# A change to a kernel

A Trainium2 kernel in raw Bass. Each change is traced through the code before it is run; then its result is given, and at the end why.

## The inputs

From the reference program:

~~~python
D_MODEL = 1024
BATCH = 1
SEQ = 256
DEPTH = 2
GRID_W = 64
CTX_LEN = 256
N_MIXERS = 2
EXPAND = 2
D_INNER = EXPAND * D_MODEL
HG_HEAD_DIM = 128
HG_HEADS = D_INNER // HG_HEAD_DIM
HG_CHUNK = 32
N_HG_LAYERS = (DEPTH + 1) // 2
MLA_NOPE_DIM = 128
MLA_ROPE_DIM = 64
MLA_V_DIM = 128
MLA_HEADS = D_INNER // MLA_V_DIM
MLA_Q_RANK = D_MODEL // 4
MLA_KV_RANK = D_MODEL // 8
MLA_SCALE = (MLA_NOPE_DIM + MLA_ROPE_DIM) ** -0.5
N_MLA_LAYERS = DEPTH // 2
ROPE_THETA = 10000.0
ROPE_AXIS_DIM = MLA_ROPE_DIM // 2
Q_BLOCK = 128
NORM_EPS = 1e-6
N_Q_HEADS = 8
N_KV_HEADS = 2
HEAD_DIM = 64
Q_PER_KV = N_Q_HEADS // N_KV_HEADS
ATTN_WIDTH = N_Q_HEADS * HEAD_DIM
KV_WIDTH = N_KV_HEADS * HEAD_DIM
WINDOW = 128
BLOCK = 128
ROPE_BASE = 10000.0
POOL_GROUPS = 4
POOL_GROUP_DIM = 64
POOL_WIDTH = POOL_GROUPS * POOL_GROUP_DIM
POOL_WINDOWS = (2, 4, 8, 16)
FOURIER_GROUPS = 4
FOURIER_GROUP_DIM = 64
FOURIER_WIDTH = FOURIER_GROUPS * FOURIER_GROUP_DIM
N_BRANCHES = 3
D_FF = 2816
def setup_inputs(seed=0):
    out = dict(first_inputs(seed))
    for name, value in second_inputs(seed + 1).items():
        if name != "x":
            out[name + "_2"] = value
    return out
def setup_inputs(seed=0):
    import zlib
    import numpy as np
    out = dict(_drawn_inputs(seed))
    spreads = {}
    factors = {'mla_qa_norm': 2.774,
     'ctx_2': 4.292,
     'norm_mix_2': 8.0,
     'norm_ffn_2': 8.0,
     'attn_sink_2': 8.0,
     'pool_scale_2': 8.0}
    for name, (base, spread) in spreads.items():
        noise = np.random.default_rng([zlib.crc32(name.encode()), seed]).standard_normal(out[name].shape)
        drawn = base * np.exp(spread * noise) if base else spread * noise
        out[name] = __import__('jax').numpy.asarray(drawn.astype(out[name].dtype))
    for name, factor in factors.items():
        out[name] = (out[name] * factor).astype(out[name].dtype)
    return out
~~~

## The kernel

This version passes the check below. Parts that the changes do not touch are left out, as marked.

~~~python
import concourse.bass as bass
from concourse import mybir
from contextlib import ExitStack, contextmanager
import numpy as np
D = 1024
KT = D // 128
CTX = 256
LAT = 256
T = CTX + LAT
NG = T // 128
EPS = 1e-6
HG_HEADS = 16
# ... lines 13 to 17 left out
QB_W = 192
# ... lines 19 to 23 left out
FT = D_FF // 128
# ... lines 25 to 31 left out
def raised(n):
    return n + 1
class Steps:
    def __init__(self, eng, sem):
        self.eng, self.sem, self.n = eng, sem, 0
    def mark(self, ins):
        self.n = self.n + 1
        ins.then_inc(self.sem, 1)
    def settle(self):
        self.eng.wait_ge(self.sem, self.n)
    def link(self, ins):
        self.mark(ins)
        self.settle()
    @contextmanager
    def loop(self, first, end, per):
        base = self.n
        with self.eng.Fori(first, end) as i:
            self.n = base + (i - first) * per
            yield i
            if self.max_of(self.n) != base + (end - 1 - first) * per + per:
                raise ValueError(f"a turn links {self.max_of(self.n) - base - (end - 1 - first) * per} steps")
        self.n = base + (end - first) * per
# ... lines 54 to 60 left out
        self.stages, self.count, self.loads = {}, 0, [0] * len(loaded)
# ... lines 62 to 68 left out
        self.stages[name] = dict(slots=slots, words=words, turns=turns, parts=parts, first=self.count, first_slot=first_slot, at=at,
                                 loads=self.loads[first_slot:first_slot + slots], need=need, total=total, turned=turned)
# ... lines 71 to 80 left out
    def wait_loaded(self, eng, name, j, turn):
        s = self.stages[name]
        eng.wait_ge(self.loaded[s["first_slot"] + j], s["loads"][j] + 16 * s["parts"][j] * (turn + 1))
# ... lines 84 to 104 left out
def build(nc, w, const, out):
    F32, I32 = mybir.dt.float32, mybir.dt.int32
    ALU, ACT, AX = mybir.AluOpType, mybir.ActivationFunctionType, mybir.AxisListType.X
    V, S, PE = nc.vector, nc.scalar, nc.tensor
    ctx = ExitStack()
    with ctx:
        def sb(name, words, dt=F32):
            return ctx.enter_context(nc.sbuf_tensor(name, [128, words], dt))[:, :]
        def sem(name):
            return ctx.enter_context(nc.semaphore(name))
        ps = ctx.enter_context(nc.psum_tensor("ps", [128, 8, 512], F32))[:, :, :]
        STAT = 7
        def view(ap, *dims, at=0):
            return bass.AP(ap.tensor, ap.offset + at, [list(ap.ap[0])] + [list(d) for d in dims])
# ... lines 119 to 121 left out
        hT = sb("hT", KT * T).rearrange("p (k t) -> p k t", k=KT)
# ... lines 123 to 136 left out
        root = sb("root", T)
        sink = sb("sink", 16)
        ARENA = 29100
        arena = sb("arena", ARENA)
# ... lines 141 to 148 left out
        at = Place()
# ... lines 150 to 152 left out
        at = Place()
# ... lines 154 to 175 left out
        at = Place()
# ... lines 177 to 190 left out
        mla_end = at.at
        y_sq = arena[:, 8192:12288].rearrange("p (k t) -> p k t", k=8)
        z_sq = Pm.rearrange("p b t -> p (b t)").rearrange("p (k t) -> p k t", k=8)
        at = Place()
# ... lines 195 to 205 stand in the diff
        nsink = at(16)
        fcs = at(2 * T).rearrange("p (b t) -> p b t", b=2)
        b_tables = at.at
        if mla_end > b_tables:
# ... lines 210 to 212 left out
        amask = at(256).rearrange("p (g t) -> p g t", g=2)
        poolm = at(2 * 4 * 256).rearrange("p (s g t) -> p s g t", s=2, g=4)
        dftm = at(2 * 512).rearrange("p (s t) -> p s t", s=2)
        dftc = at(256).rearrange("p (a t) -> p a t", a=2)
# ... lines 217 to 224 stand in the diff
        hid = at(FT * T).rearrange("p (f t) -> p f t", f=FT)
        acc = at(4 * T).rearrange("p (b t) -> p b t", b=4)
        sgf = at(2 * T).rearrange("p (b t) -> p b t", b=2)
        C_up = [at(2 * T).rearrange("p (m t) -> p m t", m=2)]
        if at.at > b_tables:
            raise ValueError("the tables would be lost")
        at = Place(up_free)
# ... lines 232 to 234 left out
        P1_up = root
        o_out = acc.rearrange("p b t -> p (b t)").rearrange("p (g d) -> p g d", g=2)
        loaded = [sem(f"slot{j}_loaded") for j in range(6)]
        strips_used = sem("strips_used")
        x_loaded, ctx2_loaded, vec_loaded, tab_loaded, msk_loaded = sem("x_loaded"), sem("ctx2_loaded"), sem("vec_loaded"), sem("tab_loaded"), sem("msk_loaded")
        dve_step, act_step, pool_step = sem("dve_step"), sem("act_step"), sem("pool_step")
        vec_turned, vec_ready, x_turned, x_copied = sem("vec_turned"), sem("vec_ready"), sem("x_turned"), sem("x_copied")
        rows_kept, mod_turned, coef_ready = sem("rows_kept"), sem("mod_turned"), sem("coef_ready")
        mod_loaded, mod_used = sem("mod_loaded"), sem("mod_used")
        ada1_loaded, ada1_summed = [sem(f"ada1_loaded{j}") for j in range(4)], sem("ada1_summed")
        sig_c, sil_ready = sem("sig_c"), sem("sil_ready")
        mod_ready = sem("mod_ready")
        quarters_summed, quarters_kept = sem("quarters_summed"), sem("quarters_kept")
        squared, stat_summed, root_ready, normed, h_ready = (
            sem("squared"), sem("stat_summed"), sem("root_ready"), sem("normed"), sem("h_ready"))
        proj_full, act_freed, dve_freed, sig_ready = sem("proj_full"), sem("act_freed"), sem("dve_freed"), sem("sig_ready")
        kc_ready = sem("kc_ready")
        unpacked, moved, lv_full, lv_free, merged = (
            sem("unpacked"), sem("moved"), sem("lv_full"), sem("lv_free"), sem("merged"))
        kt_full, kt_free, st_full, st_ready, o_full, o_squared, ms_full, rt_ready, o_ready = (
            sem("kt_full"), sem("kt_free"), sem("st_full"), sem("st_ready"), sem("o_full"), sem("o_squared"),
            sem("ms_full"), sem("rt_ready"), sem("o_ready"))
        y_kept, x_added, half_full = sem("y_kept"), sem("x_added"), sem("half_full")
        mp_full, mp_act_kept, mp_dve_kept, rot_full, z_signed, z_kept = (
            sem("mp_full"), sem("mp_act_kept"), sem("mp_dve_kept"), sem("rot_full"), sem("z_signed"), sem("z_kept"))
        s_full, s_max, s_exp, p_ready, pt_full, pt_kept, pv_full, pv_kept = (
            sem("s_full"), sem("s_max"), sem("s_exp"), sem("p_ready"), sem("pt_full"), sem("pt_kept"), sem("pv_full"),
            sem("pv_kept"))
# ... lines 263 to 268 stand in the diff
            sem("sums_ready"), sem("first_sums_ready"), sem("turned_ready"), sem("p1_kept"), sem("c_ready"))
        one_full, two_full, five_full, six_full, seven_full = (
            sem("one_full"), sem("two_full"), sem("five_full"), sem("six_full"), sem("seven_full"))
        one_kept, two_kept, five_kept, seven_kept = sem("one_kept"), sem("two_kept"), sem("five_kept"), sem("seven_kept")
        s3_ready, s2_ready, s4_ready, t_ready, u_ready, whole_ready = (
            sem("s3_ready"), sem("s2_ready"), sem("s4_ready"), sem("t_ready"), sem("u_ready"), sem("whole_ready"))
        x_saved, x_back = sem("x_saved"), sem("x_back")
        tap_ready, conv_ready, sf_ready, hid_ready = sem("tap_ready"), sem("conv_ready"), sem("sf_ready"), sem("hid_ready")
        o_turned, out_kept, out_copied, out_stored = sem("o_turned"), sem("out_kept"), sem("out_copied"), sem("out_stored")
        ring = Ring(ring_mem, loaded, strips_used)
# ... lines 279 to 285 left out
        for l in range(2):
            ring.stage(f"in{l}", 5, 2048, 1, [1, 4, 4, 1, 1])
            ring.stage(f"merge{l}", 4, 2048, 4, [1, 1, 1, 4])
# ... lines 289 to 306 left out
        STATS = {"hg_post_a": (4, 0), "mla_pre_a": (5, 0), "hg_post_b": (6, 0), "mla_pre_b": (7, 0),
                 "mix0_a": (0, 0), "mla_post": (6, 0), "mix0_b": (7, 0), "ffn0_a": (0, 0), "ffn0_b": (7, 0), "mix1_a": (4, 0), "mix1_b": (6, 0), "ffn1_a": (0, 0), "ffn1_b": (7, 0),
                 "final_a": (4, 0), "final_b": (5, 0)}
        def stat(name, n):
            bank, col = STATS.get(name, (STAT, 0))
# ... lines 312 to 317 left out
        def norm_scalar(act, name, src, sq, n, between=lambda: None, at=0):
# ... lines 319 to 337 left out
        def whole_tensor(pe, name, n, at=0):
# ... lines 339 to 348 left out
        def norm_vector(dve, st, name, n, at=0):
# ... lines 350 to 353 left out
        def normed_vector(name, src, c0, c1, at=0):
# ... lines 355 to 417 left out
        ada1_mem = arena[:, ada1_at:ada1_at + 8192].rearrange("p (k n) -> p k n", k=8)
# ... lines 419 to 422 left out
        masks_i = masks.bitcast(I32).rearrange("p (l t) -> p l t", l=LEVELS)
        block = ctx.enter_context(nc.Block())
        wk = {n: w[n].rearrange("l (k p) n -> l p k n", p=128) for n in
              ("ada_w", "hg_w_in", "hg_w_out", "mla_w_in", "mla_w_qb", "mla_w_kvb", "mla_w_out", "w_mod_2", "w_in_2",
# ... lines 427 to 432 stand in the diff
            sp.dma_start(x_in[:, 0:2, :], w["ctx"][0].rearrange("(g p) d -> p g d", p=128)).then_inc(x_loaded, 16)
            sp.dma_start(x_in[:, 2:4, :], w["x"][0].rearrange("(g p) d -> p g d", p=128)).then_inc(x_loaded, 16)
            for rows, src in VSRC[1::2]:
                tile_, r0, r1 = rows
                sp.dma_start(v_in[tile_][r0:r1, :], src).then_inc(vec_loaded, 16)
            ring.fill(sp, "ada0", lambda j, t: [(strip("ada0", j, 2), wk["ada_w"][0][:, 2 * j:2 * j + 2, 0:1024])])
            for j in range(4):
                sp.dma_start(ada1_mem[:, 2 * j:2 * j + 2, :], wk["ada_w"][0][:, 2 * j:2 * j + 2, 1024:2048]).then_inc(ada1_loaded[j], 16)
            hg_first = ring.stages["hg_in"]["first"]
            def strip_load(i, j):
                order = HG_FIRST if isinstance(i, int) and i == 0 else HG_ORDER
                sp.dma_start(strip("hg_in", j, 8), wk["hg_w_in"][0][:, :, bass.ds(i * 256 + order[j] * 2048, 256)]
                             ).then_inc(loaded[j], 16)
            def mod_load(i, h):
                name, l, group = mod_tiles(i, h // 2)
                k0 = h % 2 * 4
                sp.dma_start(mod_mem, wk[name][l][:, k0:k0 + 4, bass.ds(group * MOD_COLS, MOD_COLS)]).then_inc(mod_loaded, 16)
            for j in range(4):
                sp.wait_ge(strips_used, ring.stages["hg_in"]["need"][j])
# ... lines 452 to 485 left out
            ring.fill(sp, "mla_z", lambda j, t: [(strip("mla_z", j, 8), mw[:, :, bass.ds(t * 1024 + j * 256 + 448, 256)])])
            def mla_b(j, t):
# ... lines 488 to 491 left out
                for k in range(2):
                    src = wk["mla_w_qb"][0][:, k, bass.ds(pair * (2 * QB_W), 2 * QB_W)].rearrange("p (h c) -> p h c", h=2)
                    out_ += [(nope[:, k], src[:, :, 0:128]), (rope[:, k], src[:, :, 128:192])]
                return out_ + [(ring.slot("mla_b", j)[:, 768:1280], wk["mla_w_kvb"][0][:, 0, bass.ds(pair * (2 * KVB_W), 2 * KVB_W)])]
            ring.fill(sp, "mla_b", mla_b)
            ring.fill(sp, "mla_out", lambda j, t: [(strip("mla_out", j, 16), wk["mla_w_out"][0][:, :, bass.ds(t * 512 + j * 128, 128)])])
            for l in range(2):
                def w_in(j, t):
                    s = strip(f"in{l}", j, 8)
                    if j not in (1, 2):
                        return [(s, wk["w_in_2"][l][:, :, j * 256:j * 256 + 256])]
                    s = s.rearrange("p k (n h c) -> p k n h c", n=2, h=2)
                    return [(s[:, :, n, h, :], wk["w_in_2"][l][:, :, 256 + h * 256 + j * 128 - 128 + n * 64:][:, :, 0:64])
                            for n in range(2) for h in range(2)]
# ... lines 506 to 512 stand in the diff
                    return [(s[0:64, 0:4, :], a[0][:, :, cols]), (s[64:128, 0:4, :], a[1][:, :, cols]),
                            (s[:, 4:6, :], wk["w_br_pool_2"][l][:, :, cols]), (s[:, 6:8, :], wk["w_br_four_2"][l][:, :, cols])]
                ring.fill(sp, f"merge{l}", merge)
                ring.fill(sp, f"out{l}", lambda j, t: [(strip(f"out{l}", j, 8), wk["w_out_2"][l][:, :, j * 256:j * 256 + 256])])
                ring.fill(sp, f"up{l}", lambda j, f: [
                    (strip(f"up{l}", j, 8)[:, :, 0:128], wk["w_up_2"][l][:, :, f * 128:f * 128 + 128]),
                    (strip(f"up{l}", j, 8)[:, :, 128:256], wk["w_up_2"][l][:, :, f * 128 + D_FF:f * 128 + D_FF + 128])])
                ring.fill(sp, f"down{l}", lambda j, t: [(strip(f"down{l}", j, FT), wk["w_down_2"][l][:, :, bass.ds(t * 512 + j * 128, 128)])])
# ... lines 521 to 527 left out
        def strip_used(mm):
            mm.then_inc(strips_used, 1)
# ... lines 530 to 532 left out
        def ada_group_tensor(pe, t):
            for j in range(4):
                if t == 0:
                    ring.wait_loaded(pe, "ada0", j, 0)
                    wj = strip("ada0", j, 2)
                else:
                    pe.wait_ge(ada1_loaded[j], 16)
                    wj = ada1_mem[:, 2 * j:2 * j + 2, :]
# ... lines 541 to 566 left out
        def hg_parts(j):
            wj = strip("hg_in", j, 8)
            return wj[:, 0:4, 0:128], wj[:, 4:8, 0:128], wj[:, 0:4, 128:256], wj[:, 4:8, 128:256]
        def hg_seven_tensor(pe, i, idx):
            j, second = divmod(idx, 2)
            a11, a12, a21, a22 = hg_parts(j)
            one, six = ps[:, 0, 0:256], ps[:, 0, 256:512]
            five, seven = ps[:, 1, 0:256], ps[:, 1, 256:512]
            def product(dst, left, right):
                for k in range(4):
                    mm = PE.matmul(dst, left[:, k, :], right[:, k, :], start=k == 0, stop=k == 3)
                return mm
# ... lines 579 to 603 left out
        def hg_project_tensor(pe, i, idx):
# ... lines 605 to 618 left out
            bank = ps[:, idx % 2, :]
            wj = strip("hg_in", j, 8)
# ... lines 621 to 644 left out
        LV = (3, 4)
        KTB = (2, 5)
        STB = (3, 4, 2)
        OB = (6, 7)
        MSB = (5, 3)
        CHAIN = ((1, 0, 3), (0, 1, 2))
        def hg_scores_tensor(pe, i, term):
# ... lines 652 to 657 left out
            for b in range(2):
                if term:
                    pe.wait_ge(lv_free, i * 16 + 2 * term + b - 1)
                for u in range(4 * b, 4 * b + 4):
                    dst = ps[:, LV[b], (u % 4) * 128:(u % 4) * 128 + 128]
# ... lines 663 to 766 left out
        def wait_strip(eng, name, j, t):
            s = ring.stages[name]
            eng.wait_ge(strips_used, t * s["slots"] + (s["first"] + j + 1))
# ... lines 770 to 917 left out
        def in_tensor(pe, l):
            b = base(l)
            c0 = CTX * l
# ... lines 921 to 923 left out
            wj = strip(name, 0, 8)
# ... lines 925 to 1008 left out
        def attend_tensor(pe, l, between):
# ... lines 1010 to 1025 left out
            for u, (j, g) in enumerate(units):
# ... lines 1027 to 1031 left out
                for h2 in range(2):
                    if u:
                        pe.wait_ge(*((pt_kept, raised(b["unit"] + u)) if h2 == 0 else (k_turned, b["kt"] + u)))
                    for n in range(4):
                        dst = n if g else n % 2 * 2 + n // 2
# ... lines 1037 to 1049 left out
        def branches_tensor(pe, l):
# ... lines 1051 to 1060 left out
            def second(ct):
                for i, s in enumerate(seqs):
                    n = ct * len(seqs) + i
                    pe.wait_ge(br_dve_kept, b["brd"] + (n + 1 if n < 2 else n + 3))
                    dst = ps[:, (7, 4)[ct], s * 256:s * 256 + 256]
                    PE.matmul(dst, dftc[:, 0, :], fcs[:, n % 2, 0:256], start=True, stop=False)
                    PE.matmul(dst, dftc[:, 1, :], fcs[:, n % 2, 256:512], start=False, stop=True).then_inc(br_full, 1)
            second(0)
            for gp in range(2):
# ... lines 1070 to 1115 stand in the diff
                    wj = strip(name, j, 8)
                    for m in range(2):
                        for k in range(8):
                            if part == "_b" and j == 1 and m == 0 and k == 4:
                                whole_tensor(pe, f"ffn{l}_a", hi - lo)
                            if part == "_a" and j == 0 and m == 0:
                                pe.wait_ge(y_ready, raised(8 * l + k + 1))
                            mm = PE.matmul(ps[:, (0 if part == "_a" else 4) + j, m * (hi - lo):(m + 1) * (hi - lo)],
                                           wj[:, k, m * 128:m * 128 + 128], yT[:, k, c0 + lo:c0 + hi], start=k == 0, stop=k == 7)
# ... lines 1125 to 1127 left out
                    strip_used(mm)
                    if j == 0:
                        ffn_norm_tensor(pe, l, "_a")
        def ffn_norm_tensor(pe, l, part):
            _, lo, hi = halves(l)["_a_b".index(part) // 2]
            pe.wait_ge(x_added, x_part(l, "out", part, 1 if part == "_a" else 7))
            quarters_tensor(pe, f"ffn{l}{part}", lambda k: hT[:, k, lo:hi], hi - lo)
        def up_region(f, name, hw):
            bank, part = {"P1": (0, 0), "P6": (0, 1), "P2": (1, 0), "P7": (1, 1), "P4": (2, 0), "P5": (2, 1), "P3": (3, 0)}[name]
            return ps[:, f % 2 * 4 + bank, part * hw:part * hw + hw]
        def up_halves(l):
            (_, a0, a1), (_, b0, b1) = halves(l)
            c0 = CTX * l
            return slice(c0 + a0, c0 + a1), slice(c0 + b0, c0 + b1), a1 - a0
        def up_tensor(pe, l):
            name = f"up{l}"
            a, b, hw = up_halves(l)
            def product(f, which, left, right, ready=None):
                for k in range(4):
                    if ready:
                        ready(k)
                    mm = PE.matmul(up_region(f, which, hw), left[:, k, :], right[:, k, 0:hw], start=k == 0, stop=k == 3)
                return mm
            def plain(f, between=lambda: None):
# ... lines 1152 to 1155 left out
                wj = strip(name, j, 8)
# ... lines 1157 to 1162 left out
            def summed(f):
                wj = strip(name, (f + 2) % 4, 8)
                sums = S_up[:, f % 2]
# ... lines 1166 to 1199 left out
        def down_tensor(pe, l):
            n = T - CTX * l
            name = f"down{l}"
            for j in range(4):
                ring.wait_loaded(pe, name, j, 0)
                wj = strip(name, j, FT)
# ... lines 1206 to 1213 left out
            for part, lo, hi in halves(l):
                for j in range(4):
# ... lines 1216 to 1218 left out
                    wj = strip(name, j, FT)
# ... lines 1220 to 1244 left out
        def _(pe):
# ... lines 1246 to 1255 left out
            for n, rows in enumerate(VROWS):
                bank, col = (6, at_) if n < 5 else (4, 0)
# ... lines 1258 to 1410 left out
        def post_scalar(act, name, first, sq, lo):
            def src(k):
# ... lines 1413 to 1415 left out
        def hg_close_scalar(act):
# ... lines 1417 to 1419 left out
            for h in range(2):
# ... lines 1421 to 1429 left out
                def src(k):
# ... lines 1431 to 1434 left out
        def mla_close_scalar(act):
# ... lines 1436 to 1447 left out
            def src(k):
# ... lines 1449 to 1489 left out
        def in_scalar(act, l):
            b = base(l)
            c0 = CTX * l
# ... lines 1493 to 1500 left out
        def attend_scalar(act, l):
            b = base(l)
            units = att_units(l)
            def exps(u):
# ... lines 1505 to 1509 left out
                for c in range(n):
                    h2, k0 = c * nk // T, c * nk % T
# ... lines 1512 to 1518 left out
            for u, (j, g) in enumerate(units):
# ... lines 1520 to 1524 left out
                S.activation(PTb[:, 0, :], ps[:, 6, :], ACT.Copy).then_inc(pt_kept, 1)
                if u % 2 == 0:
                    act.wait_ge(pt_full, b["ptf"] + 2 * u + 2)
                    S.activation(PTb[:, 1, :], ps[:, 1, :], ACT.Copy).then_inc(k_turned, 1)
# ... lines 1529 to 1531 left out
        def branches_scalar(act, l):
            b = base(l)
            ns = 2 - l
            def four(ct):
                act.wait_ge(br_full, b["br"] + (3 * ns + 2 if ct == 0 else 4 * ns + 4))
                S.activation(brT[:, 6 + ct, l * 256:T], ps[:, (7, 4)[ct], l * 256:T], ACT.Copy).then_inc(br_act_kept, 1)
            four(0)
            for gp in range(2):
                act.wait_ge(br_full, b["br"] + 3 * ns + 2 + gp + 1)
                S.activation(brT[:, 4 + gp, l * 256:T], ps[:, (3, 6)[gp], l * 256:T], ACT.Identity,
                             scale=vecs[:, PSC + 2 * l + gp:PSC + 2 * l + gp + 1]).then_inc(br_act_kept, 1)
# ... lines 1543 to 1554 stand in the diff
        def up_scalar(act, l):
            n = T - CTX * l
            def gate(f):
                act.wait_ge(conv_ready, FT * l + f + 1)
                S.activation(sgf[:, f % 2, 0:n], acc[:, f % 2 * 2 + 1, 0:n], ACT.Sigmoid).then_inc(sf_ready, 1)
            for f in range(FT):
                act.wait_ge(strips_used, ring.stages[f"up{l}"]["first"] + f + 1)
                S.activation(P1_up[:, 0:n // 2], up_region(f, "P1", n // 2), ACT.Copy).then_inc(p1_kept, 1)
                act.wait_ge(c_ready, FT * l + f + 1)
                if f >= 2:
                    act.wait_ge(hid_ready, raised(FT * l + f - 1))
# ... lines 1566 to 1572 left out
        def _(act):
# ... lines 1574 to 1633 left out
            def x_ready(l, name, part, cols):
                def src(k):
# ... lines 1636 to 1638 left out
            for l in range(2):
                c0 = CTX * l
# ... lines 1641 to 1661 left out
        def hg_unpack_vector(dve, st, i):
            first = isinstance(i, int) and i == 0
# ... lines 1664 to 1673 left out
        def hg_scores_vector(dve, st, i, term):
            src = [ps[:, LV[b], :].rearrange("p (u t) -> p u t", u=4) for b in range(2)]
            dst = [A_w[:, 4 * b:4 * b + 4, :] for b in range(2)]
# ... lines 1677 to 1695 left out
        def hg_states_vector(dve, st, i):
            for s in range(3):
                dve.wait_ge(st_full, i * 3 + s + 1)
                for hd in range(2):
                    for d in range(2):
                        src = ps[:, STB[s], (hd * 2 + d) * 128:(hd * 2 + d) * 128 + 128]
                        dst = St[:, d, hd, s, :]
                        if s == 0:
                            ins = V.tensor_copy(dst, src)
                        else:
                            tot = Tw[:, d * PC + (hd * 4 + CHAIN[d][s]) * 128:][:, 0:1]
                            ins = V.scalar_tensor_tensor(dst, St[:, d, hd, s - 1, :], tot, src, ALU.mult, ALU.add)
# ... lines 1708 to 1780 left out
        def hg_mods_vector(dve, i, s_):
            name, l, group = mod_tiles(i, s_)
            dst, bias = mod_target(name, l)
# ... lines 1784 to 1887 left out
        def attend_vector(dve, st, l):
            b = base(l)
            units = att_units(l)
            for u, (j, g) in enumerate(units):
# ... lines 1892 to 1895 left out
                for c in range(n):
                    x = view(sc, (1, nk), at=(u % 2) * 2 * T + c * nk)
                    ins = V.tensor_scalar(x, x, stb[:, u % 2, 4, c:c + 1], None, ALU.mult)
                ins.then_inc(p_ready, 1)
                if u + 2 < len(units):
                    att_top_vector(dve, st, l, u + 2)
                if u % 2:
                    dve.wait_ge(pt_full, b["ptf"] + 2 * u + 2)
                    dve.wait_ge(pv_full, b["pv"] + u)
                    V.tensor_copy(PTb[:, 1, :], ps[:, 1, :]).then_inc(k_turned, 1)
        def branches_vector(dve, l):
            b = base(l)
            ns = 2 - l
            def spectra(n):
# ... lines 1910 to 1912 left out
                V.tensor_copy(fcs[:, n % 2, :], ps[:, 2 + n, :]).then_inc(br_dve_kept, 1)
            for n in range(2):
                spectra(n)
            for gp in range(2):
                dve.wait_ge(br_full, b["br"] + 2 * ns + gp + 1)
# ... lines 1918 to 1937 stand in the diff
        def out_vector(dve, l, part):
            c0 = CTX * l
            h, lo, hi = [(h, lo, hi) for h, (p, lo, hi) in enumerate(halves(l)) if p == part][0]
            for k in range(8):
# ... lines 1942 to 1947 left out
                add_gated(k, ps[:, 4 * h + k // 2, k % 2 * w_:k % 2 * w_ + w_], c0 + lo, mod_b[l][:, 16 + k, c:c + 1]).then_inc(x_added, 1)
        def up_turned_vector(dve, st, l):
            a, b, hw = up_halves(l)
            dve.wait_ge(h_ready, h_end[f"ffn{l}_b"])
            V.tensor_tensor(T_up[:, 0, :, 0:hw], hT[:, 4:8, b], hT[:, 0:4, b], ALU.subtract).then_inc(turned_ready, 1)
            V.tensor_tensor(hT[:, 0:4, b], hT[:, 0:4, b], hT[:, 0:4, a], ALU.subtract).then_inc(turned_ready, 1)
            dve.wait_ge(turned_ready, 4 * l + 2)
            V.tensor_tensor(T_up[:, 1, :, 0:hw], hT[:, 4:8, b], hT[:, 0:4, b], ALU.subtract).then_inc(turned_ready, 1)
            dve.wait_ge(turned_ready, 4 * l + 3)
            V.tensor_tensor(T_up[:, 2, :, 0:hw], hT[:, 4:8, a], T_up[:, 1, :, 0:hw], ALU.subtract).then_inc(turned_ready, 1)
        def up_parts(l, f):
            wj = strip(f"up{l}", (f + 2) % 4, 8)
            return wj[:, 0:4, 0:128], wj[:, 4:8, 0:128], wj[:, 0:4, 128:256], wj[:, 4:8, 128:256]
        def up_vector(dve, st, l):
            n, ns = T - CTX * l, 2 - l
            hw = n // 2
            def gather(f):
                P = lambda which: up_region(f, which, hw)
                U = lambda i: U_up[:, i, 0:hw]
                C = C_up[f % 2]
                dve.wait_ge(strips_used, ring.stages[f"up{l}"]["first"] + f + 1)
                dve.wait_ge(p1_kept, FT * l + f + 1)
                if f >= 2:
                    dve.wait_ge(tap_ready, 2 * (FT * l + f - 1))
                st.mark(V.tensor_tensor(U(0), P1_up[:, 0:hw], P("P6"), ALU.add))
                V.tensor_tensor(C[:, 0, 0:hw], P1_up[:, 0:hw], P("P2"), ALU.add)
                st.settle()
                st.mark(V.tensor_tensor(U(1), U(0), P("P7"), ALU.add))
                st.mark(V.tensor_tensor(U(2), U(0), P("P5"), ALU.add))
                st.settle()
                V.tensor_tensor(C[:, 1, 0:n].rearrange("p (s t) -> p s t", s=2), view(U(1), (0, 2), (1, hw)),
                                ps[:, f % 2 * 4 + 2, 0:n].rearrange("p (s t) -> p s t", s=2), ALU.add)
                V.tensor_tensor(C[:, 0, hw:n], U(2), P("P3"), ALU.add).then_inc(c_ready, 1)
            def conv(f):
                dve.wait_ge(tap_ready, 2 * (FT * l + f + 1))
                dve.wait_ge(c_ready, FT * l + f + 1)
                for k, (d0, s0) in ((0, (1, 0)), (2, (0, 1))):
                    for part in range(2):
                        dst = view(acc, (256, ns), (1, 255), at=(f % 2 * 2 + part) * T + d0)
                        src = C_up[f % 2][:, part, 0:n].rearrange("p (s t) -> p s t", s=ns)[:, :, s0:s0 + 255]
                        ins = V.scalar_tensor_tensor(dst, src, tap(l, k, f, part), dst, ALU.mult, ALU.add)
# ... lines 1989 to 1997 left out
            def first_sums(f):
                a11, _, a21, a22 = up_parts(l, f)
                sums = S_up[:, f % 2]
# ... lines 2001 to 2013 left out
        def down_first_vector(dve, l):
            for j in range(4):
                wait_strip(dve, f"down{l}", j, 0)
                for c in range(l, 2):
                    ins = add_gated(j, ps[:, j, (c - l) * 256:(c - l) * 256 + 256], c * 256, mod_b[l][:, 40 + j, c:c + 1])
                ins.then_inc(x_added, 1)
        def down_vector(dve, l, part):
            c0 = CTX * l
# ... lines 2022 to 2030 left out
        def _(dve):
# ... lines 2032 to 2122 left out
            dve.wait_ge(x_added, 24)
            normed_vector("mix0_b", lambda k: xT[:, k, CTX:T], CTX, T, at=CTX)
            for l in range(2):
# ... lines 2126 to 2131 stand in the diff
                modulate_coef(st, mod_b[l][:, 32:40, :], vecs[:, FFN + 8 * l:FFN + 8 * l + 8])
                for part, lo, hi in halves(l):
                    out_vector(dve, l, part)
                    norm_vector(dve, st, f"ffn{l}{part}", hi - lo, at=lo)
                    normed_vector(f"ffn{l}{part}", lambda k: xT[:, k, c0 + lo:c0 + hi], c0 + lo, c0 + hi, at=lo)
# ... lines 2137 to 2142 left out
                for c, (part, lo, hi) in enumerate(halves(l)):
# ... lines 2144 to 2160 left out
        def _(pool):
# ... lines 2162 to 2164 left out
            with pool.Fori(1, PAIRS) as i:
                for j in range(4):
                    a11, a12, _, _ = hg_parts(j)
                    pool.wait_ge(s3_ready, nth(i, j))
                    pool.wait_ge(one_kept, nth(i, j))
                    nc.gpsimd.tensor_tensor(a11, S1_hg, a11, ALU.subtract).then_inc(s2_ready, 1)
                    pool.wait_ge(two_kept, nth(i, j))
                    pool.wait_ge(s2_ready, nth(i, j))
                    nc.gpsimd.tensor_tensor(a12, a12, a11, ALU.subtract).then_inc(s4_ready, 1)
                move_pool(pool, i)
            pool.wait_ge(o_ready, raised(2 * PAIRS))
            pool.dma_start(ctx2_in, w["ctx_2"][0].rearrange("(g p) d -> p g d", p=128)).then_inc(ctx2_loaded, 16)
            nc.gpsimd.memset(poolw, 0.0).then_inc(pool_step, 1)
            for dst, name in ((cosb, "cosb"), (sinb, "sinb"), (rotb, "rotb"), (cosm, "cosm"), (sinm, "sinm"), (rotm, "rotm"),
                              (amask, "amask"), (poolm, "poolm"), (dftm, "dftm"), (dftc, "dftc")):
                pool.dma_start(dst, const[name]).then_inc(tab_loaded, 16)
            pool.wait_ge(pool_step, 1)
            for l in range(2):
                for g in range(4):
                    e = g % 2 * 64
                    pool.dma_start(poolw[e:e + 64, l, g // 2, e:e + 64], w["pool_w_2"][l, g]).then_inc(tab_loaded, 16)
            steps = Steps(pool, pool_step)
# ... lines 2187 to 2192 stand in the diff
                    ring.wait_loaded(pool, f"up{l}", j, t)
                    sums = S_up[:, f % 2]
                    a11, a12, a21, a22 = up_parts(l, f)
                    if f >= 2:
                        pool.wait_ge(first_sums_ready, (FT - 2) * l + f - 1)
                    else:
                        steps.mark(G.tensor_tensor(sums[:, 0], a21, a22, ALU.add))
                        G.tensor_tensor(sums[:, 2], a11, a21, ALU.subtract)
                        steps.settle()
                    steps.link(G.tensor_tensor(sums[:, 1], sums[:, 0], a11, ALU.subtract))
                    G.tensor_tensor(sums[:, 3], a12, sums[:, 1], ALU.subtract).then_inc(sums_ready, 1)
# ... lines 2204 to 2273 left out
~~~

## The check

Each version is built for the chip and then run in the instruction-level simulator with its race detector on. The run must end, and the outputs must be finite and agree with the reference within bounds. A version can fail by a data race, a semaphore race, a deadlock, NaN or inf, wrong values, a read of memory that it has not written, or a refusal by the build. The simulator fills memory that was never written with NaN and refuses most reads of bytes that still belong to an earlier tile.

## Change 1, to the kernel above

~~~diff
--- before.py
+++ after.py
@@ -195,11 +195,14 @@
         brT = at(8 * T).rearrange("p (k t) -> p k t", k=8)
         yT = at(8 * T).rearrange("p (k t) -> p k t", k=8)
         q_raw = yT[:, 0:4, :]
+        k_at = at.at
         kb = at(T)
         k_rot = at(LAT)
         vb = at(NG * 128).rearrange("p (g c) -> p g c", g=NG)
+        u_at = at.at
         ub = at(NG * 256).rearrange("p (g c) -> p g c", g=NG)
         fb = at(NG * 256).rearrange("p (g c) -> p g c", g=NG)
+        sc_at = at.at
         sc = at(4 * T).rearrange("p (u h t) -> p u h t", u=2, h=2)
         PTb = at(2 * T).rearrange("p (h t) -> p h t", h=2)
         stb = at(40).rearrange("p (u n c) -> p u n c", u=2, n=5)
@@ -217,8 +220,13 @@
         poolw = at(512).rearrange("p (l a t) -> p l a t", l=2, a=2)
         pooled_at = at.at
         pooled = at(2 * T).rearrange("p (b t) -> p b t", b=2)
-        gts = at(3 * T).rearrange("p (b t) -> p b t", b=3)
-        brg = at(3 * T).rearrange("p (b t) -> p b t", b=3)
+        T_mg = at(3 * 4 * 256).rearrange("p (s k t) -> p s k t", s=3, k=4)
+        S_mg = [at(4 * 512).rearrange("p (s k n) -> p s k n", s=4, k=4),
+                arena[:, u_at:u_at + 4 * 512].rearrange("p (s k n) -> p s k n", s=4, k=4)]
+        U_mg = arena[:, k_at:k_at + 3 * 256].rearrange("p (s t) -> p s t", s=3)
+        G_mg = [arena[:, sc_at + b * 2 * T:sc_at + (b + 1) * 2 * T].rearrange("p (m t) -> p m t", m=2) for b in range(2)]
+        Y_mg = PTb
+        P1_mg = root
         up_free = pooled_at
         ctx2_in = view(pooled, (D, 2), (1, D))
         at = Place()
@@ -263,6 +271,8 @@
         in_full, in_act_kept, in_dve_kept, qj_ready, k_turned = (
             sem("in_full"), sem("in_act_kept"), sem("in_dve_kept"), sem("qj_ready"), sem("k_turned"))
         br_full, br_act_kept, br_dve_kept = sem("br_full"), sem("br_act_kept"), sem("br_dve_kept")
+        mg_turned, mg_first_sums, mg_sums, mg_one_kept, mg_gathered = (
+            sem("mg_turned"), sem("mg_first_sums"), sem("mg_sums"), sem("mg_one_kept"), sem("mg_gathered"))
         mg_full, gates_ready, mg_read, y_ready, out_full = (
             sem("mg_full"), sem("gates_ready"), sem("mg_read"), sem("y_ready"), sem("out_full"))
         sums_ready, first_sums_ready, turned_ready, p1_kept, c_ready = (
@@ -427,6 +437,7 @@
                "w_br_pool_2", "w_br_four_2", "w_out_2", "w_up_2", "w_down_2")}
         def strip(name, j, k):
             return ring.slot(name, j).rearrange("p (k n) -> p k n", k=k)
+        MG_ORDER = (1, 2, 0)
         HG_FIRST, HG_ORDER = (2, 3, 0, 4, 1), (2, 4, 0, 3, 1)
         @block.sync
         def _(sp):
@@ -506,7 +517,7 @@
                 ring.fill(sp, f"in{l}", w_in)
                 def merge(j, t):
                     if j < 3:
-                        return [(strip(f"merge{l}", j, 8), wk["w_in_2"][l][:, :, bass.ds(t * 256 + (1280 + j * 1024), 256)])]
+                        return [(strip(f"merge{l}", j, 8), wk["w_in_2"][l][:, :, bass.ds(t * 256 + (1280 + MG_ORDER[j] * 1024), 256)])]
                     s = strip(f"merge{l}", 3, 8)
                     cols = bass.ds(t * 256, 256)
                     a = w["w_br_attn_2"][l].rearrange("(h j p) n -> h p j n", h=2, p=64)
@@ -1070,46 +1081,71 @@
                 pe.wait_ge(br_dve_kept, b["brd"] + 3 + gp)
                 PE.matmul(ps[:, (3, 6)[gp], l * 256:512], poolw[:, l, gp, :], pooled[:, gp, l * 256:512], start=True, stop=True).then_inc(br_full, 1)
             second(1)
+        MS = 12
+        def mg_bank(i):
+            return 6 if i == 1 else 4
+        def mg_parts(l, s):
+            wj = strip(f"merge{l}", s % 3, 8)
+            return wj[:, 0:4, 0:128], wj[:, 4:8, 0:128], wj[:, 0:4, 128:256], wj[:, 4:8, 128:256]
+        def mg_region(l, s, name, hw):
+            if l == 0:
+                bank, part = {"P1": (0, 0), "P6": (0, 1), "P2": (1, 0), "P7": (1, 1), "P4": (2, 0), "P5": (2, 1), "P3": (3, 0)}[name]
+            else:
+                bank, part = {"P1": (0, 0), "P6": (0, 1), "P2": (0, 2), "P7": (0, 3), "P4": (1, 0), "P5": (1, 1), "P3": (1, 2)}[name]
+                bank = bank + s % 2 * 2
+            return ps[:, bank, part * hw:part * hw + hw]
+        def mg_pair(l, s, n):
+            bank = 2 if l == 0 else s % 2 * 2 + 1
+            return ps[:, bank, 0:n].rearrange("p (s t) -> p s t", s=2)
         def merge_tensor(pe, l):
             b = base(l)
             n, c0 = T - CTX * l, CTX * l
             name = f"merge{l}"
+            a, b_, hw = up_halves(l)
             pe.wait_ge(pv_kept, raised(b["pvk"] + 4))
-            with pe.Fori(0, 4) as t:
+            def product(s, which, left, right):
+                for k in range(4):
+                    mm = PE.matmul(mg_region(l, s, which, hw), left[:, k, :], right[:, k, 0:hw], start=k == 0, stop=k == 3)
+                return mm
+            for s in range(MS):
+                t, i = divmod(s, 3)
+                ring.wait_loaded(pe, name, i, t)
+                a11, a12, _, a22 = mg_parts(l, s)
+                sums = S_mg[s % 2]
+                if s == 0:
+                    pe.wait_ge(br_dve_kept, 6 + 4 * l)
+                    pe.wait_ge(br_act_kept, 4 * (l + 1))
+                elif l == 0 or s >= 2:
+                    pe.wait_ge(mg_gathered, MS * l + (s if l == 0 else s - 1))
+                product(s, "P1", a11, hT[:, 0:4, a])
+                product(s, "P2", a12, hT[:, 4:8, a])
+                if s == 0:
+                    pe.wait_ge(mg_turned, 4 * l + 4)
+                product(s, "P4", a22, T_mg[:, 2])
+                pe.wait_ge(mg_first_sums, MS * l + s + 1)
+                product(s, "P7", sums[:, 2], T_mg[:, 0])
+                product(s, "P5", sums[:, 0], hT[:, 0:4, b_])
+                pe.wait_ge(mg_sums, MS * l + s + 1)
+                product(s, "P6", sums[:, 1], T_mg[:, 1])
+                strip_used(product(s, "P3", sums[:, 3], hT[:, 4:8, b_]))
+                if i == 0:
+                    ring.wait_loaded(pe, name, 3, t)
+                if s > (0, 3, 1)[i]:
+                    pe.wait_ge(mg_read, raised(MS * l + s - (0, 2, 1)[i]))
+                wj = strip(name, 3, 8)
+                k0, k1 = ((4, 6), (6, 8), (0, 4))[i]
                 for m in range(2):
-                    for j in range(3):
-                        if m == 0:
-                            ring.wait_loaded(pe, name, j, t)
-                        if j == 0:
-                            pe.wait_ge(gates_ready, raised(t * 6 + (3 * m + 24 * l)))
-                        wj = strip(name, j, 8)
-                        for k in range(8):
-                            mm = PE.matmul(ps[:, j, 0:n], wj[:, k, m * 128:m * 128 + 128], hT[:, k, c0:T], start=k == 0, stop=k == 7)
-                        if m == 0:
-                            mm.then_inc(mg_full, 1)
-                        else:
-                            strip_used(mm)
-                    if m == 0:
-                        ring.wait_loaded(pe, name, 3, t)
-                        pe.wait_ge(br_act_kept, b["bract"] + 4)
-                    pe.wait_ge(mg_read, raised(t * 2 + (m + 8 * l)))
-                    wj = strip(name, 3, 8)
-                    for j, (k0, k1) in enumerate(((0, 4), (4, 6), (6, 8))):
-                        for k in range(k0, k1):
-                            mm = PE.matmul(ps[:, 3 + j, 0:n], wj[:, k, m * 128:m * 128 + 128], brT[:, k, c0:T],
-                                           start=k == k0, stop=k == k1 - 1)
-                        if j < 2 or m == 0:
-                            mm.then_inc(mg_full, 1)
-                strip_used(mm)
-        def wait_merge(eng, l, t, m, bank):
-            if m == 1 and bank in (0, 1, 2, 5):
-                wait_strip(eng, f"merge{l}", min(bank, 3), t)
-            else:
-                eng.wait_ge(mg_full, t * 8 + (32 * l + (4 if m else 1) + bank))
+                    for k in range(k0, k1):
+                        mm = PE.matmul(ps[:, mg_bank(i) + m, 0:n], wj[:, k, m * 128:m * 128 + 128], brT[:, k, c0:T],
+                                       start=k == k0, stop=k == k1 - 1)
+                if i < 2:
+                    mm.then_inc(mg_full, 1)
+                else:
+                    strip_used(mm)
         def out_tensor(pe, l):
             c0 = CTX * l
             name = f"out{l}"
-            pe.wait_ge(gates_ready, raised(24 * l + 24))
+            pe.wait_ge(mg_gathered, MS * (l + 1))
             for part, lo, hi in halves(l):
                 for j in range(4):
                     ring.wait_loaded(pe, name, j, 0)
@@ -1543,12 +1579,13 @@
             four(1)
         def merge_scalar(act, l):
             n = T - CTX * l
-            with act.Fori(0, 4) as t:
-                for m in range(2):
-                    act.wait_ge(mg_read, raised(t * 2 + (m + 8 * l)))
-                    for j in range(3):
-                        wait_merge(act, l, t, m, j)
-                        S.activation(gts[:, j, 0:n], ps[:, j, 0:n], ACT.Sigmoid).then_inc(gates_ready, 1)
+            hw = n // 2
+            for s in range(MS):
+                t, i = divmod(s, 3)
+                wait_strip(act, f"merge{l}", i, t)
+                S.activation(P1_mg[:, 0:hw], mg_region(l, s, "P1", hw), ACT.Copy).then_inc(mg_one_kept, 1)
+                act.wait_ge(mg_gathered, MS * l + s + 1)
+                S.activation(G_mg[s % 2][:, :, 0:n], G_mg[s % 2][:, :, 0:n], ACT.Sigmoid).then_inc(gates_ready, 1)
         def tap(l, k, f, part):
             at_ = f + CONV + (l * 3 + k) * 44 + part * FT
             return vecs[:, at_:at_ + 1]
@@ -1918,20 +1955,64 @@
                 V.tensor_copy(pooled[:, gp, l * 256:T], ps[:, (1, 6)[gp], l * 256:T]).then_inc(br_dve_kept, 1)
             for n in range(2, 2 * ns):
                 spectra(n)
+        def mg_first_vector(dve, l, s):
+            a11, _, a21, a22 = mg_parts(l, s)
+            ring.wait_loaded(dve, f"merge{l}", s % 3, s // 3)
+            if s >= 2:
+                wait_strip(dve, f"merge{l}", (s - 2) % 3, (s - 2) // 3)
+            V.tensor_tensor(S_mg[s % 2][:, 0], a21, a22, ALU.add)
+            V.tensor_tensor(S_mg[s % 2][:, 2], a11, a21, ALU.subtract).then_inc(mg_first_sums, 1)
         def merge_vector(dve, st, l):
             n, c0 = T - CTX * l, CTX * l
-            with st.loop(0, 4, 2) as t:
+            hw = n // 2
+            def gather(s):
+                P = lambda which: mg_region(l, s, which, hw)
+                U = lambda i: U_mg[:, i, 0:hw]
+                C = G_mg[s % 2]
+                wait_strip(dve, f"merge{l}", s % 3, s // 3)
+                dve.wait_ge(mg_one_kept, MS * l + s + 1)
+                if s >= 2:
+                    dve.wait_ge(mg_read, raised(MS * l + s - 1))
+                if s >= 1:
+                    dve.wait_ge(mg_gathered, MS * l + s)
+                st.mark(V.tensor_tensor(U(0), P1_mg[:, 0:hw], P("P6"), ALU.add))
+                V.tensor_tensor(C[:, 0, 0:hw], P1_mg[:, 0:hw], P("P2"), ALU.add)
+                st.settle()
+                st.mark(V.tensor_tensor(U(1), U(0), P("P7"), ALU.add))
+                st.mark(V.tensor_tensor(U(2), U(0), P("P5"), ALU.add))
+                st.settle()
+                V.tensor_tensor(C[:, 1, 0:n].rearrange("p (s t) -> p s t", s=2), view(U(1), (0, 2), (1, hw)), mg_pair(l, s, n), ALU.add)
+                V.tensor_tensor(C[:, 0, hw:n], U(2), P("P3"), ALU.add).then_inc(mg_gathered, 1)
+            def blend(s):
+                t, i = divmod(s, 3)
+                dve.wait_ge(gates_ready, raised(MS * l + s + 1))
+                if i < 2:
+                    dve.wait_ge(mg_full, 8 * l + 2 * t + i + 1)
+                else:
+                    wait_strip(dve, f"merge{l}", 3, t)
+                bank = mg_bank(i)
+                src = ps[:, bank:bank + 2, 0:n]
+                dst = yT[:, 2 * t:2 * t + 2, c0:T]
+                if i == 0:
+                    V.tensor_tensor(dst, src, G_mg[s % 2][:, :, 0:n], ALU.mult).then_inc(mg_read, 1)
+                    return
+                if i == 2:
+                    st.settle()
+                V.tensor_tensor(Y_mg[:, :, 0:n], src, G_mg[s % 2][:, :, 0:n], ALU.mult).then_inc(mg_read, 1)
+                dve.wait_ge(mg_read, raised(MS * l + s + 1))
+                if i == 1:
+                    st.mark(V.tensor_tensor(dst, dst, Y_mg[:, :, 0:n], ALU.add))
+                    return
                 for m in range(2):
-                    M = t * 2 + m
-                    dve.wait_ge(y_ready, raised(M + 8 * l))
-                    for j in range(3):
-                        dve.wait_ge(gates_ready, raised(M * 3 + (24 * l + j + 1)))
-                        wait_merge(dve, l, t, m, 3 + j)
-                        ins = V.tensor_tensor(brg[:, j, 0:n], ps[:, 3 + j, 0:n], gts[:, j, 0:n], ALU.mult)
-                    ins.then_inc(mg_read, 1)
-                    dve.wait_ge(mg_read, raised(M + (8 * l + 1)))
-                    st.link(V.tensor_tensor(brg[:, 0, 0:n], brg[:, 0, 0:n], brg[:, 1, 0:n], ALU.add))
-                    V.tensor_tensor(view(yT, (1, n), at=M * T + c0), brg[:, 0, 0:n], brg[:, 2, 0:n], ALU.add).then_inc(y_ready, 1)
+                    V.tensor_tensor(dst[:, m], dst[:, m], Y_mg[:, m, 0:n], ALU.add).then_inc(y_ready, 1)
+            mg_first_vector(dve, l, 1)
+            for s in range(MS):
+                gather(s)
+                if s + 2 < MS:
+                    mg_first_vector(dve, l, s + 2)
+                if s >= 3 and s % 3 == 1:
+                    dve.wait_ge(y_ready, raised(8 * l + 2 * (s // 3)))
+                blend(s)
         def add_gated(k, src, col, gate):
             x = view(xT, (1, src.shape[-1]), at=k * T + col)
             return V.scalar_tensor_tensor(x, src, gate, x, ALU.mult, ALU.add)
@@ -2126,6 +2207,7 @@
                 c0 = CTX * l
                 in_vector(dve, st, l)
                 attend_vector(dve, st, l)
+                mg_first_vector(dve, l, 0)
                 branches_vector(dve, l)
                 merge_vector(dve, st, l)
                 dve.wait_ge(h_ready, h_end[f"mix{l}_b"])
@@ -2187,6 +2269,21 @@
             steps.n = 1
             G = nc.gpsimd
             for l in range(2):
+                a, b, hw = up_halves(l)
+                h_rest, h_top = hT[:, 4:8, b], hT[:, 0:4, b]
+                pool.wait_ge(strips_used, ring.stages[f"in{l}"]["first"] + 5)
+                G.tensor_tensor(T_mg[:, 0, :, 0:hw], h_rest, h_top, ALU.subtract).then_inc(mg_turned, 1)
+                G.tensor_tensor(h_top, h_top, hT[:, 0:4, a], ALU.subtract).then_inc(mg_turned, 1)
+                pool.wait_ge(mg_turned, 4 * l + 2)
+                G.tensor_tensor(T_mg[:, 1, :, 0:hw], h_rest, h_top, ALU.subtract).then_inc(mg_turned, 1)
+                pool.wait_ge(mg_turned, 4 * l + 3)
+                G.tensor_tensor(T_mg[:, 2, :, 0:hw], hT[:, 4:8, a], T_mg[:, 1, :, 0:hw], ALU.subtract).then_inc(mg_turned, 1)
+                for s in range(MS):
+                    a11, a12, _, _ = mg_parts(l, s)
+                    sums = S_mg[s % 2]
+                    pool.wait_ge(mg_first_sums, MS * l + s + 1)
+                    steps.link(G.tensor_tensor(sums[:, 1], sums[:, 0], a11, ALU.subtract))
+                    G.tensor_tensor(sums[:, 3], a12, sums[:, 1], ALU.subtract).then_inc(mg_sums, 1)
                 pool.wait_ge(y_ready, raised(8 * l + 8))
                 for f in range(FT):
                     t, j = f // 4, (f + 2) % 4
~~~

### Trace

1. Hunks in order.
 - Buffers: `k_at`, `u_at`, `sc_at` record addresses. `gts`, `brg` go. `T_mg` (3072 words) and `S_mg[0]` (2048) are new; `S_mg[1]` lies on `ub`+`fb`, `U_mg` on `kb`+`k_rot`, `G_mg` on `sc`, `Y_mg` on `PTb`, `P1_mg` on `root`.
 - Five semaphores: `mg_turned`, `mg_first_sums`, `mg_sums`, `mg_one_kept`, `mg_gathered`.
 - `MG_ORDER` permutes the gate strips of slots 0 to 2.
 - `merge_tensor`: 12 steps of seven products in banks 0-3, branch products in banks 4-7. `wait_merge` goes; `out_tensor` waits on `mg_gathered`.
 - `merge_scalar`: copy of P1, then an in-place sigmoid.
 - `merge_vector`: first sums, gather, blend.
 - `mg_first_vector(dve, l, 0)` goes between attention and branches.
 - Pool: turned operands into `T_mg` and `hT`, second sums.

2. Space. The printed allocations run: `brT`, `yT` 8192; `kb`, `k_rot`, `vb` 1280; `ub`, `fb` 2048; `sc`, `PTb` 3072; `stb`, `nsink`, `fcs` 1080, giving 15672. Tables (six of them on left-out lines) and `poolw` add 5376, so `pooled_at` is 21048. `pooled`, `T_mg`, `S_mg[0]` end at 27192, below 29100. Aliases: `S_mg[1]` takes 2048 = 1024+1024; `U_mg` 768 = 512+256; `G_mg` 2048. All fit exactly.

3. Algebra. `a11` is K-top/m0, `a12` K-rest/m0, `a21` K-top/m1, `a22` K-rest/m1. Sums: S1 = a21+a22, S3 = a11-a21, S2 = S1-a11, S4 = a12-S2. Pool: `T_mg[0]` = B22-B12; `h_top` becomes B12-B11; `T_mg[1]` = B22-(B12-B11); `T_mg[2]` = B21-`T_mg[1]`, the negative of Winograd's T4. The gather forms P1+P2, U2 = P1+P6, U3 = U2+P7, then U3+P4 (sign right with the negated T4), U3+P5, and U2+P5+P3. These are the four blocks of the product. `mg_pair` puts P4 and P5 side by side: bank 2 at 0 and 256 for l=0; bank 1 or 3 at 0 and 128 for l=1. The arithmetic holds.

4. Gate to branch pairing. Slot 0 holds gate 1 and meets k 4..5 (pool), slot 1 gate 2 and k 6..7 (fourier), slot 2 gate 0 and k 0..3 (attention). This agrees with the old triples.

5. Does Pool overwrite `hT` while it is needed? It waits `strips_used` for `first + 5`, all five input strips; the tail of `in_tensor` is not printed. P1 and P2 read only half a, which Pool leaves alone. P5 and P3 come after `mg_turned >= 4*l + 4`. Pool's third operation reads the new `h_top` behind `4*l+2`, the fourth reads `T_mg[1]` behind `4*l+3`. These accesses are ordered.

6. PE entry. `br_dve_kept >= 6 + 4*l`: l=0 has 4 spectra and 2 pooled copies, 6; l=1 adds 2+2, total 10. `br_act_kept >= 4*(l+1)`: two `four` and two pool copies per layer. All readers of banks 1, 2, 3, 4, 6, 7 in the branches are behind these, as is every `brT` write.

7. Product banks, l=0: step 1 waits `mg_gathered >= 1`, step 11 waits 11, and each gather follows `mg_one_kept`, so both readers are finished. For l=1, step 0 uses banks 0,1 and step 1 banks 2,3; step 2 waits 12+1 = 13, gather 0 of that layer; step 11 waits 22, through gather 9, which used the same pair. Every product closes before the next `start`, so clearing a bank's bits spoils no open sum; the Trainium skill's PSUM page makes that clear bank-wide, and finished data stays.

8. Branch banks. `raised` implies an initial increment, since the old first wait was for 1. s=0: no wait, after step 6. s=1 (banks 6,7): none needed. s=2 (banks 4,5): `raised(1)`, blend 0. s=3: `raised(3)`, blend 2. s=4: `raised(2)`, blend 1. s=11: `raised(10)`, blend 9, the last reader of 4,5. Each reader is covered.

9. Counts. Per t the PE raises `strips_used` for slots 0, 1, 2, then 3, matching `wait_strip`. `mg_full` rises twice per t; blend waits `8*l + 2*t + i + 1`, at most 16. `mg_read` rises 12 per layer, `y_ready` 8, `gates_ready` 12; waits at the last step are `raised(24)`, matching.

10. Can the strip sums race with a refill or with PE? `mg_first_vector` waits for the load. PE posts the strip only after `mg_first_sums` and `mg_sums`, so Vector and Pool have finished reading it. Writing `S_mg[s % 2]` waits for strip s-2. Pool's `sums[:, 1]` and `[:, 3]` follow `mg_first_sums` and inherit that order; `steps.link` orders S2 before S4.

11. First use of aliases. `S_mg[0]` for s=0 is written before the branches and is disjoint from `pooled` and from the 2048 words of `ctx2_in`. `S_mg[1]` is written after `branches_vector`, whose waits on `br_full` cover the first-stage matmuls that read `ub` and `fb`; `second(1)` reads `fcs`. `sc` and `PTb` are free: last odd unit waits for `pt_full`, and blend 1 follows later PE work. `S_up` follows `y_ready`, which follows all `T_mg` and `S_mg` reads.

12. Same-engine reuse on Vector. Gather s writes `U_mg` after `mg_gathered >= MS*l+s`; each dependent pair has `settle`. `G_mg[s % 2]` is rewritten behind `mg_read` of blend s-2. Could `P1_mg` be overwritten early in l=1, where PE runs ahead? The scalar engine itself waited `mg_gathered` for step s-1 before its sigmoid, so no. Blend i=1 reads the `yT` pair written by i=0 behind `mg_read` of s; i=2 settles the marked add before overwriting `Y_mg`; s=4, 7, 10 wait `y_ready` 2, 4, 6 raised, before `Y_mg` is reused.

13. Cycles? s=0: PE needs first sums 1, the Pool sums and `mg_turned`; none depends on gather. Vector makes sums 2 before gather 0. At s=1 Vector's load wait is for slot 0, turn 1, which needs strip 0 used and slot 3 of turn 0 already issued. In the middle, s=4: sums 6 needs slot 0 turn 2, freed by step 3; slot 3 turn 1 needs step 2's branch product, whose own `mg_read` wait needs only blend 0. At s=11 no further sums are requested. It advances.

14. Exit. `out_tensor` writes banks 0-3 after all gathers. It waits every `y_ready` in part a before reaching banks 4-7, so blends 10 and 11 are over.

15. Legality. Blend reads one PSUM operand over two banks plus SBUF; gather operations have one PSUM input each; Pool touches SBUF only. Shapes are `[128, 2, n]` throughout.

16. Weighing. No fault follows from the printed lines. The riskiest new access is Pool's in-place write of `hT[:, 0:4, b]`, closed by the wait on all five input strips before it and by `mg_turned` before P5. Unprinted uses of `gts` or `brg` and the tail of `in_tensor` remain as residual risk. The forecast is a pass.

Verdict before the run: it passes the check (chance of passing: 83 in 100).

### Result

The version passed the check. It also gave the right result on a Trainium2 chip.

## Why change 1 passed

A near version failed with a data race:

~~~text
PsumBankConflict: PSUM bank conflict (core 0): PE WRITE(ps) and the earlier DVE READ(ps) both use PSUM bank 4, partitions 0-31, and nothing orders them: the earlier instruction is DVE instruction #1205 and engine PE is only synchronized with DVE instructions through #1202.
Prior Instruction I-11170 : DVE TensorTensor wait:S[dve_step]>=318 out=[dt.float32@arena_set+13568:[[29100, 128], [1, 1024]]] in=[dt.float32@ps_set+2048:[[4096, 128], [1, 1024]], dt.float32@arena_set+11520:[[29100, 128], [1, 1024]]] op=AluOpType.mult  update:S[mg_read]++1
[cut]
~~~

From that version to this one:

~~~diff
--- before.py
+++ after.py
@@ -1131,6 +1131,6 @@
                 if i == 0:
                     ring.wait_loaded(pe, name, 3, t)
-                if s >= (2, 3, 1)[i]:
-                    pe.wait_ge(mg_read, raised(MS * l + s - (1, 2, 0)[i]))
+                if s > (0, 3, 1)[i]:
+                    pe.wait_ge(mg_read, raised(MS * l + s - (0, 2, 1)[i]))
                 wj = strip(name, 3, 8)
                 k0, k1 = ((4, 6), (6, 8), (0, 4))[i]
~~~

The easiest place to break is the reuse of banks 4 and 5. `mg_bank` gives them to both i=0 and i=2, so two consecutive steps (2 then 3) share them, while i=1 has 6 and 7.

`raised(n)` counts one initial increment, so `raised(k)` means that k blends have read. The passing line makes step 3 wait `raised(3)`, blends 0 to 2. Step 2 waits `raised(1)`, blend 0, and step 4 waits `raised(2)`, blends 0 and 1.

The near version subtracted `(1, 2, 0)[i]`, so step 3 waited only `raised(2)`, blends 0 and 1, and steps 6 and 9 were short in the same way.

The message names that pair. Its read starts at word 2048 of `ps`, bank 4, and spans 1024 words. Its other input, 11520, is `G_mg[0]`, and its output, 13568, is `Y_mg`; with the `dve_step` wait this is a layer 0 blend with i=2 and even s, step 2 or 8.

PE was ordered through #1202. That is likely the last add of the same step's gather, known through `mg_gathered`; the two first sums come next, then the multiply #1205.

The deciding rule is in the message and in the Trainium skill's PSUM page: two engines on one bank and quadrant must be ordered. That page reports a hardware collision error when such accesses overlap. The near version was not run on a chip.

The trace in hindsight. The forecast was right. Step 8 decided it: `raised(1)`, `raised(3)`, `raised(2)` and `raised(10)` recount correctly, and `raised(3)` at step 3 covers what the near version left open there.

Step 15 is false where it says "Shapes are `[128, 2, n]` throughout": most gather operations are `[128, hw]`, the one through `mg_pair` is `[128, 2, hw]`, and the last adds are `[128, n]`.

Step 6 lists the branch banks without bank 5, which `spectra` reads at layer 0; the wait for 6 covers it too. Steps 5 and 13 rested on left-out lines, the tail of `in_tensor` and the ring's fill. The pass supports both for the simulator, and the separate chip run gave right results.

To carry over. When a rewrite lets steps of a rotation share PSUM banks unevenly, work out for each position which earlier step last read that bank, and check that the wait counts that read, most of all where neighbouring steps use the same bank.
